# A change to a kernel

A Trainium2 kernel in Tile for eight cores. Each change is traced through the code before it is run; then its result is given, and at the end why.

## The inputs

From the reference program:

~~~python
D_MODEL = 1024
BATCH = 1
SEQ = 512
DEPTH = 2
CTX_LEN = 256
GRID_W = 64
SGU_HEADS = 4
SGU_HEAD_DIM = 64
SGU_W = SGU_HEADS * SGU_HEAD_DIM
CHUNK = 128
FNET_GROUPS = 4
FNET_GROUP_DIM = 64
FNET_W = FNET_GROUPS * FNET_GROUP_DIM
MLA_HEADS = 4
QK_NOPE_DIM = 128
QK_ROPE_DIM = 64
QK_DIM = QK_NOPE_DIM + QK_ROPE_DIM
V_DIM = 128
Q_LORA = 256
KV_LORA = 128
MLA_W = MLA_HEADS * V_DIM
Q_BLOCK = 128
ROPE_THETA = 10000.0
OFF_U = 0
OFF_V = OFF_U + SGU_W
OFF_F = OFF_V + SGU_W
OFF_Q = OFF_F + FNET_W
OFF_KV = OFF_Q + Q_LORA
OFF_KR = OFF_KV + KV_LORA
IN_W = OFF_KR + QK_ROPE_DIM
MIX_W = SGU_W + FNET_W + MLA_W
N_EXPERTS = 16
EC_FACTOR = 2
D_EXPERT = 512
EPS = 1e-6
kernel_name = "hybrid_dit_sgu_fnet_mla_ecmoe"
_drawn_inputs = setup_float32
def setup_float32(seed: int = 0) -> dict:
    key = jax.random.key(0)
    ks = jax.random.split(key, 22)
    def nrm(k, shape, scale):
        return jax.random.normal(k, shape, jnp.float32) * scale
    return {
        "x": nrm(ks[0], (BATCH, SEQ, D_MODEL), 1.0),
        "c": nrm(ks[1], (BATCH, D_MODEL), 1.0),
        "ctx": nrm(ks[2], (BATCH, CTX_LEN, D_MODEL), 1.0),
        "c_ctx": nrm(ks[3], (D_MODEL,), 1.0),
        "w_ada": nrm(ks[4], (DEPTH, D_MODEL, 6 * D_MODEL), 0.5 * D_MODEL ** -0.5),
        "b_ada": nrm(ks[5], (DEPTH, 6 * D_MODEL), 0.01),
        "w_in": nrm(ks[6], (DEPTH, D_MODEL, IN_W), D_MODEL ** -0.5),
        "sgu_norm": 1.0 + nrm(ks[7], (DEPTH, SGU_W), 0.01),
        "w_sgu": nrm(ks[8], (DEPTH, SGU_HEADS, CHUNK, CHUNK), CHUNK ** -0.5),
        "b_sgu": 1.0 + nrm(ks[9], (DEPTH, SGU_HEADS, CHUNK), 0.01),
        "q_lora_norm": 1.0 + nrm(ks[10], (DEPTH, Q_LORA), 0.01),
        "w_uq": nrm(ks[11], (DEPTH, Q_LORA, MLA_HEADS * QK_DIM), Q_LORA ** -0.5),
        "kv_lora_norm": 1.0 + nrm(ks[12], (DEPTH, KV_LORA), 0.01),
        "w_ukv": nrm(ks[13], (DEPTH, KV_LORA, MLA_HEADS * (QK_NOPE_DIM + V_DIM)), KV_LORA ** -0.5),
        "q_norm": 1.0 + nrm(ks[14], (DEPTH, QK_DIM), 0.01),
        "k_norm": 1.0 + nrm(ks[15], (DEPTH, QK_DIM), 0.01),
        "w_out": nrm(ks[16], (DEPTH, MIX_W, D_MODEL), MIX_W ** -0.5),
        "w_router": nrm(ks[17], (DEPTH, D_MODEL, N_EXPERTS), D_MODEL ** -0.5),
        "w_gate": nrm(ks[18], (DEPTH, N_EXPERTS, D_MODEL, D_EXPERT), D_MODEL ** -0.5),
        "w_up": nrm(ks[19], (DEPTH, N_EXPERTS, D_MODEL, D_EXPERT), D_MODEL ** -0.5),
        "w_down": nrm(ks[20], (DEPTH, N_EXPERTS, D_EXPERT, D_MODEL), D_EXPERT ** -0.5),
    }
def setup_float32(seed=0):
    import zlib
    import numpy as np
    out = dict(_drawn_inputs(seed))
    spreads = {}
    factors = {'ctx': 4.679,
     'b_ada': 4.495,
     'sgu_norm': 8.0,
     'b_sgu': 8.0,
     'q_lora_norm': 8.0,
     'kv_lora_norm': 8.0,
     'q_norm': 8.0,
     'k_norm': 8.0}
    for name, (base, spread) in spreads.items():
        noise = np.random.default_rng([zlib.crc32(name.encode()), seed]).standard_normal(out[name].shape)
        drawn = base * np.exp(spread * noise) if base else spread * noise
        out[name] = __import__('jax').numpy.asarray(drawn.astype(out[name].dtype))
    for name, factor in factors.items():
        out[name] = (out[name] * factor).astype(out[name].dtype)
    return out
def setup_inputs():
    return {k: jnp.asarray(v).astype(jnp.bfloat16) for k, v in setup_float32(0).items()}
~~~

## The kernel

This version passes the check below. Parts that the changes do not touch are left out, as marked.

~~~python
import numpy as np
import concourse.bass as bass
from concourse import mybir
F32, F16, BF, I32 = mybir.dt.float32, mybir.dt.float16, mybir.dt.bfloat16, mybir.dt.int32
ACT = mybir.ActivationFunctionType
ALU = mybir.AluOpType
AX = mybir.AxisListType
GROUPS = [list(range(8))]
CORES = ("core_a", "core_b", "hbm")
GC = 0.7978845608028654
def input_shard_spec():
    return {
# ... lines 13 to 20 left out
def _tables():
# ... lines 22 to 28 left out
    c5, s5 = dft(512, 512 ** -0.5)
# ... lines 30 to 59 left out
    for r in range(8):
        for g in range(2):
            for b in range(2):
                pos = np.full(64, r) if b == 0 else np.arange(64)
                for s in range(2):
                    rows = slice(g * 64 + b * 32 + s * 16, g * 64 + b * 32 + s * 16 + 16)
# ... lines 66 to 71 left out
def kernel(tc, ins, outs):
    nc = tc.nc
    V, S, G, PE = nc.vector, nc.scalar, nc.gpsimd, nc.tensor
# ... lines 75 to 80 left out
    with es:
        cst = es.enter_context(tc.sbuf_pool(name="cst", bufs=1))
# ... lines 83 to 85 left out
        w2 = es.enter_context(tc.sbuf_pool(name="w2", bufs=2))
        sm = es.enter_context(tc.sbuf_pool(name="sm", bufs=4))
        ps = es.enter_context(tc.psum_pool(name="ps", bufs=8))
        es.enter_context(tc.manual_schedule(engines={mybir.EngineType.PE, mybir.EngineType.SP, mybir.EngineType.Pool}))
        def bank(dt=F32):
            n = 512 if dt == F32 else 1024
            return ps.tile([128, n], dt, name="bank", tag="bank")
# ... lines 93 to 113 left out
        crow = cst.tile([16, 128], BF, name="crow")
        load(crow[0:8, :], ins["c"][0, :].rearrange("(t p) -> t p", p=128))
        load(crow[8:16, :], ins["c_ctx"][:].rearrange("(t p) -> t p", p=128))
        id32 = cst.tile([128, 128], F32, name="id32")
# ... lines 118 to 123 left out
        def load_u(l, gate=None):
            d = L[l]
            d["wukv"] = wp.tile([128, 4, 256], BF, name="wukv", tag="wukv")
            if gate is not None:
                G.tensor_copy(d["wukv"][0:1, 0, 0:1], gate)
# ... lines 129 to 131 left out
        def load_in(l, part, gate=None):
# ... lines 133 to 137 left out
            if gate is not None:
                G.tensor_copy(w[0:1, 0, 0:1], gate)
# ... lines 140 to 147 left out
        def load_n(l):
            d = L[l]
            d["sgn"] = st.tile([96, 256], BF, name=f"sgn{l}")
            load(d["sgn"][:], ins["sgu_norm"][l].partition_broadcast(96))
# ... lines 152 to 156 left out
        def load_out(l, half, gate=None):
            d = L[l]
            w = wp.tile([128, 4, 1024], BF, name="wout", tag=f"wout{half}")
            d[f"wout{half}"] = w
            if gate is not None:
                G.tensor_copy(w[0:1, 0, 0:1], gate)
            load(w[:], ins["w_out"][l].rearrange("(t p) f -> p t f", p=128)[:, half * 4:half * 4 + 4, :])
        def load_r(l):
            d = L[l]
            d["wr"] = st.tile([128, 8, 16], BF, name=f"wr{l}")
            load(d["wr"][:], ins["w_router"][l].rearrange("(t p) e -> p t e", p=128))
        def load_moe(l, e, which, gate=None):
            d = L[l]
            for w in which:
                nm, src = {"g": ("wg", ins["w_gate"]), "u": ("wu", ins["w_up"]), "d": ("wd", ins["w_down"])}[w]
                a = mp.tile([128, 4, 1024] if w == "d" else [128, 8, 512], BF, name=nm, tag=nm)
                if gate is not None:
                    G.tensor_copy(a[0:1, 0, 0:1], gate)
                    gate = None
                load(a[:], src[l, e].rearrange("(t p) f -> p t f", p=128))
                d[nm + str(e)] = a
# ... lines 178 to 180 left out
        vrow = cst.tile([10, 128], BF, name="vrow")
# ... lines 182 to 185 left out
        rrow = cst.tile([4, 64], BF, name="rrow")
        load(rrow[0:2, :], ins["q_norm"][:, 128:192])
        load(rrow[2:4, :], ins["k_norm"][:, 128:192])
        rope = cst.tile([128, 192], F32, name="rope")
        load(rope[:], tabs["rope"][bass.ds(pid, 1), :, :].rearrange("o p f -> (o p) f"))
        mhalf = cst.tile([128, 4], F32, name="mhalf")
        G.memset(mhalf[:], -0.5)
        ones = cst.tile([128, 1], BF, name="ones")
# ... lines 194 to 202 stand in the diff
            V.memset(oneh[:, h, h:h + 1], 1.0)
        qrz = [cst.tile([128, 2, 2, 128], F16, name=f"qrz{i}") for i in range(2)]
        for q in qrz:
            G.memset(q[:], 0.0)
        def stage_s(l):
            d = L[l]
            d["wst"] = st.tile([64, 4, 4, 128], BF, name="wst", tag="part1" if l == 0 else "rx4")
            G.memset(d["wst"][:], 0.0)
            if l == 0:
                d["wsct"] = st.tile([32, 4, 2, 128], BF, name="wsct", tag="vC")
                G.memset(d["wsct"][:], 0.0)
        stage_s(0)
        def gelu2(x, shape, tag):
            a = w2.tile(shape, F32, name="g_a", tag=tag + "a", bufs=1)
            S.activation(a[:], x, ACT.Square, scale=(0.044715 * GC) ** 0.5)
            V.scalar_tensor_tensor(a[:], a[:], GC, x, ALU.add, ALU.mult)
            S.activation(a[:], a[:], ACT.Tanh)
            V.scalar_tensor_tensor(a[:], a[:], 1.0, x, ALU.add, ALU.mult)
            return a
        def warm(n):
            b = bank()
            for _ in range(n):
                PE.matmul(b[:].rearrange("p (a f) -> p a f", a=4), id16[:], id16[:].unsqueeze(1).to_broadcast([128, 4, 128]), start=True, stop=True)
        def conds(nt):
            return [(0, 0, 64)] + ([(1, 64, 96)] if nt == 96 else [])
        def row_bcast(b, nt, eps):
            r = sm.tile([128, 1], F32, name="rcol", tag="rcol")
# ... lines 230 to 232 left out
            rsq = sm.tile([128, 1], F32, name="rsq", tag="rsq")
            G.tensor_tensor(rsq[0:nt, :], r[0:nt, :], r[0:nt, :], ALU.mult)
            rbs = w2.tile([128, 96], F32, name="rb", tag="rb")
            S.copy(rbs[:, 0:nt], b2[:, 0:nt])
# ... lines 237 to 245 left out
        def normalize(xv, rb, nt):
            t_ = w2.tile([128, 8, 96], F32, name="xn", tag="xn", bufs=1)
            for hb in range(2):
                V.tensor_tensor(t_[:, hb * 4:hb * 4 + 4, 0:nt], xv[hb], rb[0][:, 0:nt].unsqueeze(1).to_broadcast([128, 4, nt]), ALU.mult)
            return t_
        def modulate(xv, rb, mod, part, nt, lo, xn=None):
            t_ = xn
            if xn is None:
                t_ = w2.tile([128, 8, 96], F32, name="xn", tag="xn", bufs=1)
                for hb in range(2):
                    for t, c0, c1 in conds(nt):
                        sc = mod[:, (part + 1) * 8 + hb * 4:(part + 1) * 8 + hb * 4 + 4, t:t + 1].to_broadcast([128, 4, c1 - c0])
                        V.tensor_tensor(t_[:, hb * 4:hb * 4 + 4, c0:c1], xv[hb][:, :, c0:c1], sc, ALU.mult)
            hh = w2.tile([128, 8, 96], F16, name="hh", tag="hh", bufs=1)
            hl = w2.tile([128, 8, 96], F16, name="hl", tag="hl", bufs=1) if lo else None
            chunks = ((V, 0, 3), (G, 6, 8), (V, 3, 6))
            rb, rbs = rb[0], rb[1]
            for eng, a, z in chunks:
                h = t_[:, a:z, 0:nt]
                if xn is None:
                    eng.tensor_tensor(h, h, (rb if eng is V else rbs)[:, 0:nt].unsqueeze(1).to_broadcast([128, z - a, nt]), ALU.mult)
                else:
                    for t, c0, c1 in conds(nt):
                        sc = mod[:, (part + 1) * 8 + a:(part + 1) * 8 + z, t:t + 1].to_broadcast([128, z - a, c1 - c0])
                        eng.tensor_tensor(t_[:, a:z, c0:c1], t_[:, a:z, c0:c1], sc, ALU.mult)
                for t, c0, c1 in conds(nt):
                    sh = mod[:, part * 8 + a:part * 8 + z, t:t + 1].to_broadcast([128, z - a, c1 - c0])
                    o = t_ if lo else hh
                    eng.tensor_tensor(o[:, a:z, c0:c1], t_[:, a:z, c0:c1], sh, ALU.add)
                if lo:
                    S.copy(hh[:, a:z, 0:nt], h)
# ... lines 277 to 280 left out
        id_bf = cst.tile([128, 128], BF, name="id_bf")
        V.tensor_copy(id_bf[:], id32[:])
        id16 = cst.tile([128, 128], F16, name="id16")
        V.tensor_copy(id16[:], id32[:])
        csil = w2.tile([16, 128], F32, name="csil", tag="sqn64", bufs=1)
        S.activation(csil[:], crow[:], ACT.Tanh, scale=0.5)
        V.scalar_tensor_tensor(csil[:], csil[:], 1.0, crow[:], ALU.add, ALU.mult)
        cb = bank()
        PE.transpose(cb[:, 0:16], csil[:], id32[0:16, 0:16])
        chl = cst.tile([128, 8, 2, 2], F16, name="chl")
# ... lines 291 to 293 left out
        def ada_mine(l):
            bb = bank()
            brf = w2.tile([6, 128], F32, name="brf", tag="gu64a", bufs=1)
            S.copy(brf[:], brow[l][:])
            PE.transpose(bb[:, 0:6], brf[:], id32[0:6, 0:6])
            bcol = sm.tile([128, 6], F32, name="bcol", tag="bcol")
            S.copy(bcol[:], bb[:, 0:6])
# ... lines 301 to 307 left out
            V.tensor_tensor(mine[:], pv[:, :, 0, :], bcol[:].unsqueeze(2).to_broadcast([128, 6, 2]), ALU.add)
            V.tensor_tensor(mine[:], mine[:], pv[:, :, 1, :], ALU.add)
            return mine
        def ada_recv(cc, sem, mod, mine):
            inc = cc.remote_dma_broadcast_einops(mod[:].rearrange("p (r i) t -> p r (i t)", r=8), mine[:].rearrange("p i t -> p (i t)"),
                                                 remote_sem=sem, repeat="R p f -> S p R f")
            cc.wait_inc(sem, inc, acquire=[mod[:]])
        def ada_fix(mod):
            for part in (1, 4):
                V.tensor_scalar(mod[:, part * 8:part * 8 + 8, :], mod[:, part * 8:part * 8 + 8, :], 1.0, None, ALU.add)
# ... lines 318 to 328 left out
        with tc.collective(replica_groups=GROUPS, shared_outs=[mod[:]], sems=1) as cc:
            ada_recv(cc, cc.sems[0], mod, mine0)
# ... lines 331 to 333 left out
        sel = cst.tile([4, 384], F16, name="sel")
        load(sel[:], tabs["sel"][:, :])
        ind = cst.tile([4, 256], F16, name="ind")
        load(ind[:], tabs["ind"][:, :])
        dft = cst.tile([128, 640], F16, name="dft")
        load(dft[:], tabs["dft"][bass.ds(pid, 1), :, :].rearrange("o p f -> (o p) f"))
        fblk = cst.tile([128, 256], F16, name="fblk")
        load(fblk[:], tabs["fblk"][:, :])
# ... lines 342 to 347 stand in the diff
        S.copy(rrf[:, 0, :].rearrange("p (g f) -> p g f", g=2), rrow[:].unsqueeze(1).to_broadcast([4, 2, 64]))
        for g in range(2):
            dv = rrf[:, 1, g * 64:(g + 1) * 64].rearrange("p (b s i) -> p b s i", b=2, s=2)
            sv = rrow[:].rearrange("p (b s i) -> p b s i", b=2, s=2)
            for s in range(2):
                S.copy(dv[:, :, s, :], sv[:, :, 1 - s, :])
# ... lines 354 to 357 left out
        vcol = cst.tile([128, 20], F32, name="vcol")
        S.copy(vcol[:, 0:18], b[:, 0:18])
# ... lines 360 to 374 left out
        def prep_qr(l, eng):
            d = L[l]
            wqr = d["wqr"] = wp.tile([128, 2, 2, 256], BF, name="wqr", tag="wqr")
            for kt in range(2):
                qs = d["wuq"][:, kt, :, 128:192]
                eng.tensor_copy(wqr[:, kt, 0, :].rearrange("p (h f) -> p h f", h=4), qs)
                dv = wqr[:, kt, 1, :].rearrange("p (h b s i) -> p h b s i", h=4, b=2, s=2)
                sv = qs.rearrange("p h (b s i) -> p h b s i", b=2, s=2)
                for s in range(2):
                    eng.tensor_copy(dv[:, :, :, s, :], sv[:, :, :, 1 - s, :])
        def prep_u(l):
# ... lines 386 to 390 left out
            S.copy(wukT[:].rearrange("p h f -> p (h f)"), b[:, 0:512])
# ... lines 392 to 397 left out
        def prep_s(l):
# ... lines 399 to 401 left out
            for h in range(4):
                S.copy(wst[:, h, :, bass.ds((pids // 2) * 32, 32)], wv[:, h])
# ... lines 404 to 409 left out
            S.copy(wsT[:].rearrange("p h j f -> p (h j f)"), b[:])
            if l == 0:
                wsct = d["wsct"]
                wv = d["wsc"][:].rearrange("p h (q j) -> p h j q", j=2)
                for h in range(4):
                    S.copy(wsct[:, h, :, bass.ds((pids // 4) * 64, 64)], wv[:, h])
# ... lines 416 to 421 left out
                S.copy(wcT[:].rearrange("p h j f -> p (h j f)"), b[:, 0:256])
        def ag_rows(cc, sem, dst, src, p0, p1, j):
            inc = cc.remote_dma_broadcast_einops(dst[:], src[p0:p1, :].rearrange_multi_partition("(p j) f -> p j f", j=j),
                                                 remote_sem=sem, repeat="R p j f -> S (R p) j f")
            cc.wait_inc(sem, inc, acquire=[dst[:]])
        for l in range(2):
            last = l == 1
            d = L[l]
            TQ = 64 if last else 96
# ... lines 431 to 435 left out
            if l == 0:
                prep_qr(0, G)
# ... lines 438 to 440 left out
            tokk = st.tile([96, 128], F16, name="tokk", tag="tokk")
            rkm = st.tile([4, 2, 96], F16, name="rkm", tag="rkm")
            tokv = st.tile([96, 512], F16, name="tokv", tag="tokv")
# ... lines 444 to 447 left out
            vX = st.tile([128, 4, 512], F16, name="vX", tag="rx4")
            vC = st.tile([128, 2, 512], F16, name="vC", tag="vC")
            win1 = d["win1"]
            bvf, bu = bank(), bank()
            sets = [(0, 64)] + ([] if last else [(64, 32)])
            QA, QR, RQ = [], qrz, []
            cc_ = tc.collective(replica_groups=GROUPS, shared_outs=[aT[:], aK[:], kX[:], kC[:], vX[:]] + ([] if last else [vC[:]]), sems=6)
            cc = cc_.__enter__()
            s0, s1, s2, s3, s4, s5 = cc.sems
# ... lines 457 to 459 left out
            def proj(o, w, n):
                for i, hx in enumerate((hh, hl)):
                    for dt in range(8):
                        PE.matmul(o, w(dt), hx[:, dt, 0:n], start=dt == 0 and i == 0, stop=dt == 7 and i == 1)
# ... lines 464 to 470 stand in the diff
            proj(bkr[0][:, 0:96], lambda dt: d["wkr"][:, dt, 0:128], 96)
            bms = bank()
            PE.matmul(bms[0:96, 0:1], sqk[:], onesk[:], start=True, stop=True)
# ... lines 474 to 480 stand in the diff
            bks = bank()
            PE.transpose(bks[:, 0:96], bc(rkc0[:], [96, 128]), id32[0:96, 0:96])
            msgT = st.tile([128, 4, 96], F16, name="msgT", tag="msgT")
            ck = w2.tile([128, 96], F32, name="ck", tag="ck", bufs=1)
            V.tensor_tensor(kr[:, 1, :], bkr[1][:, 0:96], rt[:, 3, :], ALU.mult)
            V.tensor_tensor(ck[:], ckp[:], bks[:, 0:96], ALU.mult)
            V.tensor_tensor(kr[:, 0, :], kr[:, 0, :], kr[:, 1, :], ALU.add)
            V.tensor_copy(msgT[:, 0, :], ck[:])
            S.copy(msgT[:, 2, :], kr[:, 0, :])
# ... lines 490 to 492 left out
            i0 = cc.remote_dma_broadcast_einops(aT[:], msgT[:].rearrange("p a n -> p (a n)"), remote_sem=s0, repeat="R p f -> S p R f")
            cc.wait_inc(s0, i0, acquire=[aT[:]])
            qh = w2.tile([128, 2, 96], F16, name="qh", tag="qh", bufs=1)
            ql = w2.tile([128, 2, 96], F16, name="ql", tag="ql", bufs=1)
            sqp = w2.tile([128, 2, 96], BF, name="sqp", tag="sqp", bufs=1)
            def q_split(kt):
                col = vcol[:, l * 2 + kt:l * 2 + kt + 1]
                S.activation(qh[:, kt, 0:TQ], bq[kt][:, 0:TQ], ACT.Copy, scale=col)
                V.scalar_tensor_tensor(ql[:, kt, 0:TQ], bq[kt][:, 0:TQ], col, qh[:, kt, 0:TQ], ALU.mult, ALU.subtract)
            bkn = bank()
            for h in range(4):
                PE.matmul(bkn[:, h * 96:(h + 1) * 96], d["wukv"][:, h, 0:128], msgT[:, 0, :], start=True, stop=True)
            btk = bank(F16)
# ... lines 506 to 519 stand in the diff
            PE.matmul(brk[0:96, 0:4], sqr_[0:64, :], oneh[0:64, 4, :], start=False, stop=True)
            rkc = sm.tile([96, 4], F32, name="rkc", tag="rkc", bufs=1)
            S.copy(rkc[:], brk[0:96, 0:4])
            pw(rkc[:], rkc[:], 1e-6, False)
            bqn, bqr = bank(), bank()
            for h in range(4):
                k = 0
                for qx in (qh, ql):
                    for kt in range(2):
                        PE.matmul(bqn[:, h * 96:h * 96 + TQ], d["wuq"][:, kt, h, 0:128], qx[:, kt, 0:TQ], start=k == 0, stop=k == 3)
                        k += 1
            for o in range(2):
                for hp in range(2):
                    k = 0
                    for qx in (qh, ql):
                        for kt in range(2):
                            c0 = (o * 2 + hp) * 96
                            PE.matmul(bqr[:, c0:c0 + TQ], d["wqr"][:, kt, o, hp * 128:(hp + 1) * 128], qx[:, kt, 0:TQ], start=k == 0, stop=k == 3)
# ... lines 538 to 549 left out
            V.tensor_tensor(ra[:, :, 0:TQ], qrv[:, 0, :, :], rt[:, 0, 0:TQ].unsqueeze(1).to_broadcast([128, 2, TQ]), ALU.mult)
            V.tensor_tensor(rb_[:, :, 0:TQ], qrv[:, 1, :, :], rt[:, 1, 0:TQ].unsqueeze(1).to_broadcast([128, 2, TQ]), ALU.mult)
            V.tensor_tensor(ra[:, :, 0:TQ], ra[:, :, 0:TQ], rb_[:, :, 0:TQ], ALU.add)
            V.tensor_copy(rkm[:, 0, :], brf_[0:4, 0:96])
            V.tensor_tensor(rkm[:, 1, :], brf_[0:4, 0:96], rkm[:, 0, :], ALU.subtract)
            for kt in range(2):
                S.activation(sqp[:, kt, 0:TQ], bq[kt][:, 0:TQ], ACT.Square, scale=(192e-6 / 256) ** 0.5)
# ... lines 557 to 563 stand in the diff
            vf(range(0, 4))
            bqa = bank()
            for h in range(4):
                PE.matmul(bqa[:, h * 96:h * 96 + TQ], d["wukT"][:, h, :], nh[:, h, 0:TQ], start=True, stop=False)
                PE.matmul(bqa[:, h * 96:h * 96 + TQ], d["wukT"][:, h, :], nl[:, h, 0:TQ], start=False, stop=True)
            vf(range(4, 8))
            qav = bqa[:, 0:384].rearrange("p (h n) -> p h n", h=4)
            def q_final(si):
                c0, n = sets[si]
                qa = w2.tile([128, 2, 4, n], F16, name="qa", tag=f"qa{n}", bufs=1)
                S.copy(qa[:, 0, :, :], qav[:, :, c0:c0 + n])
                qr = qrz[si]
                parts = []
                for g in range(2):
                    rows = slice(g * 64, g * 64 + 64)
                    for hs in ((slice(0, 2),) if n == 64 else (slice(0, 1), slice(1, 2))):
                        cc0 = g * 64 if n == 64 else (2 * hs.start + g) * 32
                        parts.append((rows, hs, cc0))
                for rows, hs, cc0 in parts:
                    G.tensor_copy(qr[rows, hs, 0, cc0:cc0 + n], ra[rows, hs, c0:c0 + n])
                V.tensor_tensor(qa[:, 1, :, :], qav[:, :, c0:c0 + n], qa[:, 0, :, :], ALU.subtract)
                for rows, hs, cc0 in parts:
                    V.tensor_tensor(qr[rows, hs, 1, cc0:cc0 + n], ra[rows, hs, c0:c0 + n], qr[rows, hs, 0, cc0:cc0 + n], ALU.subtract)
                QA.append(qa)
            sqr = w2.tile([128, 2, 96], BF, name="sqr", tag="sqr", bufs=1)
            S.activation(sqr[:, :, 0:TQ], qrv[:, 0, :, :], ACT.Square)
            sqns = []
            for c0, n in sets:
                sqns.append(w2.tile([128, 4, n], BF, name="sqn", tag=f"sqn{n}", bufs=1))
# ... lines 593 to 597 left out
            def gelu_a(x, shape, tag):
                a = w2.tile(shape, F32, name="g_a", tag=tag + "a", bufs=1)
                S.activation(a[:], x, ACT.Square, scale=(0.044715 * GC) ** 0.5)
                V.scalar_tensor_tensor(a[:], a[:], GC, x, ALU.add, ALU.mult)
                S.activation(a[:], a[:], ACT.Tanh)
                return a
            def gelu_b(a, x):
                V.scalar_tensor_tensor(a[:], a[:], 1.0, x, ALU.add, ALU.mult)
            gvx, gux = bvf[0:TQ, 0:256], bu[:, 0:192].rearrange("p (f n) -> p f n", f=2)[:, :, 0:TQ]
            g2 = gelu_a(gvx, [TQ, 256], "gv")
            if not last:
                S.activation(sqns[1][:], qnv[:, :, 64:96], ACT.Square)
                q_final(1)
            gelu_b(g2, gvx)
            ssv = sm.tile([96, 2], F32, name="ssv", tag="ssv")
            junk = w2.tile([128, 512], BF, name="junk", tag="junk", bufs=1)
            S.activation(junk[0:TQ, 0:256], g2[:], ACT.Square, scale=1.0 / 16, accum_out=ssv[0:TQ, 0:1])
            S.copy(tokv[0:TQ, 256:512], bvf[0:TQ, 256:512])
            G.tensor_scalar(ssv[0:TQ, 1:2], ssv[0:TQ, 0:1], 4e-6, 4.0, ALU.add, ALU.mult)
            G.tensor_tensor(ssv[0:TQ, 1:2], ssv[0:TQ, 1:2], mhalf[0:TQ, 0:1], ALU.pow)
# ... lines 618 to 620 left out
            PT = [st.tile([128, 6, 256], F16, name="PTx", tag="PTx")]
            if not last:
                PT.append(st.tile([128, 2, 128], F16, name="PTc", tag="PTc"))
            class Job:
                pass
            def job(si, hp):
                J = Job()
                J.si, J.hp = si, hp
                J.blocks = [(0, 64, 0), (64, 32, 512)] if si == 0 else [(64, 32, 0)]
                J.W = 768 if si == 0 else 256
                return J
            def j_scores(J):
                hs = slice(2 * J.hp, 2 * J.hp + 2) if J.si == 0 else slice(0, 4)
                qa, qr = QA[J.si], QR[J.si]
                J.bk = []
                for c0, n, o in J.blocks:
                    bk = bank()
                    terms = [(qa[:, a, hs, :].rearrange("p h n -> p (h n)"), kTv[:, b, :, c0:c0 + n]) for a, b in ((0, 0), (1, 0), (0, 1))]
                    for p_ in ((J.hp,) if J.si == 0 else (0, 1)):
                        terms += [(qr[:, p_, a, :], kTv[:, 2 + b, :, c0:c0 + n]) for a, b in ((0, 0), (1, 0), (0, 1))]
                    for k, (a, b) in enumerate(terms):
                        PE.matmul(bk[:, 0:8 * n].rearrange("p (r n) -> p r n", r=8), a, b, start=k == 0, stop=k == len(terms) - 1)
                    J.bk.append(bk)
            def j_sel(J):
                sl = sel[:, J.hp * 128:(J.hp + 1) * 128] if J.si == 0 else sel[:, 256:384]
                J.rkb = []
                for c0, n, o in J.blocks:
                    brr = bank()
                    for a in range(2):
                        PE.matmul(brr[:, 0:8 * n].rearrange("p (r n) -> p r n", r=8), sl, rkv4[:, a, :, c0:c0 + n], start=a == 0, stop=a == 1)
                    rkb = w2.tile([128, 512], F32, name="rkb", tag="rkb", bufs=2)
                    S.copy(rkb[:, 0:8 * n], brr[:, 0:8 * n])
                    J.rkb.append(rkb)
            def j_max(J):
                J.sc = w2.tile([128, J.W], F32, name="sc", tag="sc768")
                J.mx = sm.tile([128, 3], F32, name="mx", tag="mx")
                for bi, (c0, n, o) in enumerate(J.blocks):
                    V.tensor_tensor_reduce(J.sc[:, o:o + 8 * n], J.bk[bi][:, 0:8 * n], J.rkb[bi][:, 0:8 * n], 1.0,
                                           -3e38 if bi == 0 else J.mx[:, 0:1], ALU.mult, ALU.max, J.mx[:, bi:bi + 1])
            def q_sums(si):
                c0, n = sets[si]
                sqn = sqns[si]
# ... lines 663 to 683 stand in the diff
            def j_exp(J):
                J.rqs = RQ[J.si][:, J.hp:J.hp + 1] if J.si == 0 else RQ[J.si][:, 0:1]
                V.scalar_tensor_tensor(J.mx[:, 2:3], J.mx[:, len(J.blocks) - 1:len(J.blocks)], -1.0, J.rqs, ALU.mult, ALU.mult)
                J.pr = w2.tile([128, J.W], F16, name="pr", tag=f"pr{J.W}")
                J.rs = sm.tile([128, 1], F32, name="rsum", tag="rsum")
                S.activation(J.pr[:], J.sc[:], ACT.Exp, bias=J.mx[:, 2:3], scale=J.rqs, accum_out=J.rs[:])
            def j_diag(J):
                ri = sm.tile([128, 1], F32, name="rinv", tag="rinv")
                V.reciprocal(ri[:], J.rs[:])
                J.dg = w2.tile([128, 128], F16, name="dg", tag="dg", bufs=3)
                V.tensor_scalar(J.dg[:], id16[:], ri[:], None, ALU.mult)
            def j_trans(J):
                tl = []
                if J.si == 0:
                    xj = J.pr[:, 0:512].rearrange("p (q j) -> p j q", j=4)
                    tl += [xj[:, j, :] for j in range(4)]
                    cv_ = J.pr[:, 512:768].rearrange("p (q j) -> p j q", j=2)
                else:
                    cv_ = J.pr[:, 0:256].rearrange("p (q j) -> p j q", j=2)
                tl += [cv_[:, j, :] for j in range(2)]
                bts = [bank(), bank()] if J.si == 0 else [bank()]
                for k, a in enumerate(tl):
                    PE.matmul(bts[k // 4][:, (k % 4) * 128:(k % 4 + 1) * 128], a, J.dg[:], start=True, stop=True)
                for i, b_ in enumerate(bts):
                    nk = min(4, len(tl) - 4 * i)
                    dst = PT[J.si][:, 4 * i:4 * i + nk, J.hp * 128:(J.hp + 1) * 128] if J.si == 0 else PT[J.si][:]
                    (S.copy if i == 0 else V.tensor_copy)(dst, b_[:, 0:nk * 128].rearrange("p (k n) -> p k n", k=nk))
# ... lines 711 to 738 stand in the diff
                    A, nj, wt = (vX, 4, d["wsT"]) if si == 0 else (vC, 2, d.get("wcT"))
                    for g in range(2):
                        h = ft * 2 + g
# ... lines 742 to 748 stand in the diff
            def fft1(ft):
                bf_ = bank()
                for j in range(4):
                    PE.matmul(bf_[:, 0:128], vX[:, j, 256 + ft * 128:384 + ft * 128], dft[:, j * 128:(j + 1) * 128], start=j == 0, stop=j == 3)
                if not last:
                    for j in range(2):
                        PE.matmul(bf_[:, 128:192], vC[:, j, 256 + ft * 128:384 + ft * 128], dft[:, 512 + j * 64:576 + j * 64], start=j == 0, stop=j == 1)
                fa = w2.tile([128, 192], F16, name="fa", tag="fa")
                S.copy(fa[:, 0:2 * TQ], bf_[:, 0:2 * TQ])
                bff.append(fa)
            def fft2(ft):
                bf2 = bank()
                for c0, n, o in [(0, 64, 0)] + ([] if last else [(64, 32, 128)]):
# ... lines 762 to 773 stand in the diff
                j_sel(Jc)
                qs = q_sums(1)
# ... lines 776 to 813 stand in the diff
            bo2 = [bank(), bank()]
            def out_mm(half, hb):
                w = d[f"wout{half}"]
                if half == 0:
                    PE.matmul(bo2[hb][:, 0:4 * TQ], id16[:], zero[:, 0:4 * TQ], start=True, stop=False)
# ... lines 819 to 824 left out
            def pv(si):
                c0, n = sets[si]
                bo = bank()
                keys = ([kX[:, j, :] for j in range(4)] if si == 0 else []) + [kC[:, j, :] for j in range(2)]
                N = 4 * n
                for k, kk in enumerate(keys):
                    PE.matmul(bo[:, 0:N], kk, PT[si][:, k, :], start=k == 0, stop=k == len(keys) - 1)
                ol = w2.tile([128, N], F16, name="ol", tag=f"ol{N}", bufs=1)
                V.tensor_copy(ol[:], bo[:, 0:N])
                ols.append(ol)
            def uv(si):
                c0, n = sets[si]
                N = 4 * n
                bv = bank()
                for h in range(4):
                    PE.matmul(bv[:, h * n:(h + 1) * n], d["wukv"][:, h, 128:256], ols[si][:, h * n:(h + 1) * n], start=True, stop=True)
                S.copy(mix[:, 4:8, c0:c0 + n], bv[:, 0:N].rearrange("p (h n) -> p h n", h=4))
            pv(0)
            if not last:
# ... lines 844 to 846 left out
            if not last:
# ... lines 848 to 853 left out
            souts = [gX[:], hX[:]] + ([] if last else [gC[:], hC[:]])
            cc_ = tc.collective(replica_groups=GROUPS, shared_outs=souts, sems=4)
            cc = cc_.__enter__()
            tmp = w2.tile([128, 8, 96], F32, name="tmp", tag="xn", bufs=1)
            sq = w2.tile([128, 8, 96], BF, name="sq", tag="sqb", bufs=1)
            for hb in range(2):
                out_mm(1, hb)
                hv = slice(hb * 4, hb * 4 + 4)
                ov = bo2[hb][:, 0:4 * TQ].rearrange("p (d n) -> p d n", d=4)
                for t, c0, c1 in conds(TQ):
# ... lines 864 to 872 stand in the diff
                V.tensor_tensor(xm[:, hv, 0:TQ], x1[:, hv, 0:TQ], scr[:, hv, 0:TQ], ALU.mult)
            b = bank()
            order = [4, 5, 6, 7, 0, 1, 2, 3]
            for dt in order:
                PE.matmul(b[0:TQ, 0:1], sq[:, dt, 0:TQ], onesd[:], start=dt == 4, stop=dt == 3)
            rr = sm.tile([128, 1], F32, name="rr", tag="rr")
            V.tensor_scalar(rr[0:TQ, :], b[0:TQ, 0:1], 1e-6, rb[2][0:TQ, :], ALU.add, ALU.mult)
            G.tensor_tensor(rr[0:TQ, :], rr[0:TQ, :], mhalf[0:TQ, 0:1], ALU.pow)
            bl = bank()
            for dt in order:
                PE.matmul(bl[0:TQ, 0:16], xm[:, dt, 0:TQ], d["wr"][:, dt, :], start=dt == 4, stop=dt == 3)
            bh = bank(F16)
            for dt in range(8):
                PE.transpose(bh[0:TQ, dt * 128:(dt + 1) * 128], xm[:, dt, 0:TQ], id16[:])
            lg = sm.tile([96, 16], F32, name="lg", tag="lg", bufs=1)
            V.scalar_tensor_tensor(lg[0:TQ, :], bl[0:TQ, 0:16], rr[0:TQ, :], shw[0:TQ, :], ALU.mult, ALU.add)
            nm = sm.tile([96, 1], F32, name="rnm", tag="rnm")
            V.tensor_reduce(nm[0:TQ, :], lg[0:TQ, :], axis=AX.X, op=ALU.max, negate=True)
            aff = st.tile([96, 16], F32, name="aff", tag="aff")
            asum = sm.tile([96, 1], F32, name="asum", tag="asum")
            S.activation(aff[0:TQ, :], lg[0:TQ, :], ACT.Exp, bias=nm[0:TQ, :], accum_out=asum[0:TQ, :])
            hs_ = st.tile([96, 1024], F16, name="hs", tag="hs")
            V.scalar_tensor_tensor(hs_[0:TQ, 0:512], bh[0:TQ, 0:512], rr[0:TQ, :], shr[0:TQ, 0:512], ALU.mult, ALU.add)
            V.reciprocal(asum[0:TQ, :], asum[0:TQ, :])
            V.tensor_scalar(aff[0:TQ, :], aff[0:TQ, :], asum[0:TQ, :], None, ALU.mult)
            V.scalar_tensor_tensor(hs_[0:TQ, 512:1024], bh[0:TQ, 512:1024], rr[0:TQ, :], shr[0:TQ, 512:1024], ALU.mult, ALU.add)
            ms.__exit__(None, None, None)
            s0, s1, s2, s3 = cc.sems
            for sem, dst, src, p0, p1, j in [(s0, gX, aff, 0, 64, 4), (s1, gC, aff, 64, 96, 2), (s2, hX, hs_, 0, 64, 4), (s3, hC, hs_, 64, 96, 2)]:
                if not (last and p0 == 64):
                    ag_rows(cc, sem, dst, src, p0, p1, j)
            cc_.__exit__(None, None, None)
# ... lines 905 to 912 left out
            jobs = [(gX, 4, 64, "x")] + ([] if last else [(gC, 2, 32, "c")])
            Ssel, Sgt, Sg = [], [], []
            rk_ = []
            for gt, nj, cap, nmx in jobs:
# ... lines 917 to 920 left out
                rows = []
                for e in (1, 0):
                    br = bank()
                    for j in range(nj):
                        PE.transpose(br[:, j * 128:(j + 1) * 128], own[:, j, e:e + 1].to_broadcast([128, 128]), id32[:])
                    rows.append(br)
                rk_.append((own, oneg, rows))
            warm(8)
            for (gt, nj, cap, nmx), (own, oneg, rows) in zip(jobs, rk_):
                N = nj * 128
                rank = st.tile([128, 2, nj], F32, name="rank" + nmx, tag="rank" + nmx)
                s_ = st.tile([128, nj, 2, cap], F16, name="ssel" + nmx, tag="tokv" if nmx == "x" else "sselc")
                for j in range(nj):
                    jk = w2.tile([128, 512], BF, name="jk", tag="junk", bufs=1)
                    S.activation(jk[:, 0:N], rows[0][:, 0:N], ACT.Sign, bias=oneg[:, j, 1:2], accum_out=rank[:, 1, j:j + 1])
                for j in range(nj):
                    jk = w2.tile([128, 512], BF, name="jk2", tag="sqb", bufs=1)
                    V.tensor_scalar(jk[:, 0:N], rows[1][:, 0:N], own[:, j, 0:1], None, ALU.is_gt, ALU.add, accum_out=rank[:, 0, j:j + 1])
                V.tensor_scalar(rank[:, 1, :], rank[:, 1, :], N - 1.0, 0.5, ALU.add, ALU.mult)
                for e in (0, 1):
                    V.tensor_tensor(s_[:, :, e, :], iota[:, 0:cap].unsqueeze(1).to_broadcast([128, nj, cap]),
                                    rank[:, e, :].unsqueeze(2).to_broadcast([128, nj, cap]), ALU.is_equal)
                sg = st.tile([128, nj, 2, cap], F16, name="sg" + nmx, tag="mix" if nmx == "x" else "sgc")
                oh = st.tile([128, nj, 2], F32, name="oh" + nmx, tag="oh" + nmx)
                G.tensor_scalar(oh[:], own[:], 0.5, None, ALU.mult)
                G.tensor_tensor(sg[:].rearrange("p j e c -> p (j e) c"), s_[:].rearrange("p j e c -> p (j e) c"),
                                oh[:].rearrange("p j e -> p (j e)").unsqueeze(2).to_broadcast([128, nj * 2, cap]), ALU.mult)
                Ssel.append(s_), Sg.append(sg)
            E = 64 if last else 96
# ... lines 950 to 1007 left out
            cc = tc.collective(replica_groups=GROUPS, shared_outs=[r[:] for r in rec] + ([] if last else [mod1[:]]), sems=2 if last else 3)
# ... lines 1009 to 1060 left out
        cc = tc.collective(replica_groups=GROUPS, shared_outs=[f[:] for f in fin], sems=2)
# ... lines 1062 to 1075 left out
~~~

## The check

Each version is built for the chip and then run in the instruction-level simulator with its race detector on. The run must end, and the outputs must be finite and agree with the reference within bounds. A version can fail by a data race, a semaphore race, a deadlock, NaN or inf, wrong values, a read of memory that it has not written, or a refusal by the build. The simulator fills memory that was never written with NaN and refuses most reads of bytes that still belong to an earlier tile. Tile gives a tile its slot at its first write; tiles of one tag take their slots in the order in which the code first writes them, while other ready work may be reordered; a deadlock over slots is found when the kernel is built.

## Change 1, to the kernel above

~~~diff
--- before.py
+++ after.py
@@ -194,9 +194,9 @@
         V.memset(ones[:], 1.0)
         onesd = cst.tile([128, 1], BF, name="onesd")
         V.memset(onesd[:], 1.0 / 1024)
-        onesk = cst.tile([128, 1], F32, name="onesk")
+        onesk = cst.tile([128, 1], BF, name="onesk")
         V.memset(onesk[:], 1.0 / 128)
-        oneh = cst.tile([128, 5, 4], F32, name="oneh")
+        oneh = cst.tile([128, 5, 4], BF, name="oneh")
         V.memset(oneh[:], 0.0)
         V.memset(oneh[:, 4, :], 1.0)
         for h in range(4):
@@ -342,6 +342,7 @@
         iota = cst.tile([128, 64], F32, name="iota")
         load(iota[:], tabs["iota"][:, :])
         load_r(0)
+        load_out(0, 0)
         vrf = w2.tile([10, 128], F32, name="vrf", tag="ol256", bufs=1)
         S.copy(vrf[:], vrow[:])
         rrf = w2.tile([4, 2, 128], F32, name="rrf", tag="junk", bufs=1)
@@ -464,7 +465,7 @@
             def proj_q(kt):
                 proj(bq[kt][:, 0:TQ], lambda dt: win0[:, dt, kt * 128:128 + kt * 128], TQ)
             proj(bkv[:, 0:96], lambda dt: win0[:, dt, 256:384], 96)
-            sqk = w2.tile([128, 96], F32, name="sqk", tag="sqk", bufs=1)
+            sqk = w2.tile([128, 96], BF, name="sqk", tag="sqk", bufs=1)
             S.activation(sqk[:], bkv[:, 0:96], ACT.Square)
             ckp = w2.tile([128, 96], F32, name="ckp", tag="ckp", bufs=1)
             S.activation(ckp[:], bkv[:, 0:96], ACT.Copy, scale=vcol[:, 8 + l:9 + l])
@@ -474,7 +475,7 @@
             rkc0 = sm.tile([96, 1], F32, name="rkc0", tag="rkc0")
             pw(rkc0[:], bms[0:96, 0:1], 1e-6)
             kr = w2.tile([128, 2, 96], F32, name="kr", tag="kr", bufs=1)
-            sqr_ = w2.tile([128, 96], F32, name="sqkr", tag="sqkr", bufs=1)
+            sqr_ = w2.tile([128, 96], BF, name="sqkr", tag="sqkr", bufs=1)
             V.tensor_tensor(kr[:, 0, :], bkr[0][:, 0:96], rt[:, 2, :], ALU.mult)
             S.activation(sqr_[:], bkr[0][:, 0:96], ACT.Square, scale=192 ** -0.5)
             proj(bkr[1][:, 0:96], lambda dt: d["wkr"][:, dt, 128:256], 96)
@@ -506,14 +507,14 @@
             PE.transpose(btk[0:96, 0:128], msgT[:, 0, :], id16[:])
             proj_q(1)
             q_split(0)
-            sqn_ = w2.tile([128, 4, 96], F32, name="sqkn", tag="sqkn", bufs=1)
+            sqn_ = w2.tile([128, 4, 96], BF, name="sqkn", tag="sqkn", bufs=1)
             S.activation(sqn_[:].rearrange("p h n -> p (h n)"), bkn[:, 0:384], ACT.Square, scale=192 ** -0.5)
             V.tensor_copy(tokk[:], btk[0:96, 0:128])
             q_split(1)
             ag_rows(cc, s1, kX, tokk, 0, 64, 4)
             ag_rows(cc, s2, kC, tokk, 64, 96, 2)
             if l == 0:
-                load_out(0, 0, tokk[0:1, 0:1])
+                load_out(0, 1, tokk[0:1, 0:1])
             brk = bank()
             for h in range(4):
                 PE.matmul(brk[0:96, 0:4], sqn_[:, h, :], oneh[:, h, :], start=h == 0, stop=False)
@@ -557,7 +558,14 @@
             i3 = cc.remote_dma_broadcast_einops(aK[:], rkm[:].rearrange("p a n -> p (a n)"), remote_sem=s3, repeat="R p f -> S p R f")
             cc.wait_inc(s3, i3, acquire=[aK[:]])
             if l == 0:
-                load_out(0, 1, rkm[0:1, 0, 0:1])
+                load_moe(0, 0, "g", rkm[0:1, 0, 0:1])
+            sqpe = []
+            for c0, n in sets:
+                hpb = 2 if n == 64 else 4
+                e_ = w2.tile([128, 2, hpb, n], BF, name="sqpe", tag=f"sqpe{n}", bufs=1)
+                for kt in range(2):
+                    G.tensor_copy(e_[:, kt], sqp[:, kt, c0:c0 + n].unsqueeze(1).to_broadcast([128, hpb, n]))
+                sqpe.append(e_)
             def vf(dts):
                 for dt in dts:
                     PE.matmul(bvf[0:TQ, :], hh[:, dt, 0:TQ], win1[:, dt, 256:768], start=dt == 0, stop=dt == 7)
@@ -663,21 +671,19 @@
                 nb = 2 if n == 64 else 1
                 hpb = 4 // nb
                 bq_ = bank()
-                brq, brh = bq_[:, 0:2], bq_[:, 2:4]
                 for b_ in range(nb):
-                    PE.matmul(brq[:, b_:b_ + 1], sqn[:, b_ * hpb:(b_ + 1) * hpb, :].rearrange("p h n -> p (h n)"), ones[:], start=True, stop=True)
+                    o = bq_[:, b_:b_ + 1]
+                    PE.matmul(o, sqn[:, b_ * hpb:(b_ + 1) * hpb, :].rearrange("p h n -> p (h n)"), ones[:], start=True, stop=False)
                     for hq in range(hpb):
                         h = b_ * hpb + hq
                         rows = slice((h % 2) * 64, (h % 2) * 64 + 64)
-                        o = brh[hq * n:(hq + 1) * n, b_:b_ + 1]
-                        for kt in range(2):
-                            PE.matmul(o, sqp[:, kt, c0:c0 + n], ones[:], start=kt == 0, stop=False)
-                        PE.matmul(o, sqr[rows, h // 2, c0:c0 + n], ones[rows, :], start=False, stop=True)
-                return nb, brq, brh
-            def q_scale(si, nb, brq, brh):
+                        PE.matmul(bq_[hq * n:(hq + 1) * n, b_:b_ + 1], sqr[rows, h // 2, c0:c0 + n], ones[rows, :], start=False, stop=False)
+                    for kt in range(2):
+                        PE.matmul(o, sqpe[si][:, kt].rearrange("p h n -> p (h n)"), ones[:], start=False, stop=kt == 1)
+                return nb, bq_
+            def q_scale(si, nb, bq_):
                 v1 = sm.tile([128, 2], F32, name="v1", tag=f"v1{nb}")
-                V.tensor_scalar(v1[:, 0:nb], brq[:, 0:nb], 192e-12, None, ALU.add)
-                V.tensor_tensor(v1[:, 0:nb], v1[:, 0:nb], brh[:, 0:nb], ALU.add)
+                V.tensor_scalar(v1[:, 0:nb], bq_[:, 0:nb], 192e-12, None, ALU.add)
                 rq = sm.tile([128, 2], F32, name="rq", tag=f"rq{nb}")
                 G.tensor_tensor(rq[:, 0:nb], v1[:, 0:nb], mhalf[:, 0:nb], ALU.pow)
                 RQ.append(rq)
@@ -711,28 +717,36 @@
             jobs_ = [job(0, 0), job(0, 1)] + ([] if last else [job(1, None)])
             J0, J1 = jobs_[0], jobs_[1]
             j_scores(J0)
+            V.scalar_tensor_tensor(tokv[0:TQ, 0:256], g2[:], ssv[0:TQ, 1:2], d["sgn"][0:TQ, :], ALU.mult, ALU.mult)
+            ag_rows(cc, s4, vX, tokv, 0, 64, 4)
+            if not last:
+                ag_rows(cc, s5, vC, tokv, 64, 96, 2)
+            cc_.__exit__(None, None, None)
+            if l == 0:
+                load_moe(0, 0, "ud", tokv[0:1, 0:1])
+                load_moe(0, 1, "gud")
+                load_r(1)
+            else:
+                load_moe(1, 0, "ud", tokv[0:1, 0:1])
+                load_moe(1, 1, "gud")
+            u2 = gelu_a(gux, [128, 2, TQ], f"gu{TQ}")
+            gelu_b(u2, gux)
+            j_sel(J0)
             j_scores(J1)
+            qs = q_sums(0)
+            j_max(J0)
+            q_scale(0, *qs)
+            j_sel(J1)
+            j_exp(J0)
+            j_max(J1)
+            j_exp(J1)
+            j_diag(J0)
             b = bank()
             nt = 96 if l == 0 else 64
             for ft in range(2):
                 PE.matmul(b[:, ft * 96:ft * 96 + nt], ind[:, ft * 128:(ft + 1) * 128], d["bs"][:, 0:nt], start=True, stop=True)
             bsT = d["bsT"] = st.tile([128, 2, 96], F32, name="bsT", tag="bsT")
             S.copy(bsT[:, :, 0:nt], b[:, 0:192].rearrange("p (f n) -> p f n", f=2)[:, :, 0:nt])
-            V.scalar_tensor_tensor(tokv[0:TQ, 0:256], g2[:], ssv[0:TQ, 1:2], d["sgn"][0:TQ, :], ALU.mult, ALU.mult)
-            ag_rows(cc, s4, vX, tokv, 0, 64, 4)
-            if not last:
-                ag_rows(cc, s5, vC, tokv, 64, 96, 2)
-            cc_.__exit__(None, None, None)
-            j_sel(J0)
-            qs = q_sums(0)
-            q_scale(0, *qs)
-            if l == 0:
-                load_moe(0, 0, "gud", tokv[0:1, 0:1])
-                load_moe(0, 1, "gud")
-                load_r(1)
-            else:
-                load_moe(1, 0, "ud", tokv[0:1, 0:1])
-                load_moe(1, 1, "gud")
             def sgu(ft):
                 bz = bank()
                 for si, (c0, n) in enumerate(sets):
@@ -742,7 +756,7 @@
                         for j in range(nj):
                             PE.matmul(bz[g * 64:g * 64 + 64, c0:c0 + n], A[:, j, h * 64:64 + h * 64], wt[:, h, j, :],
                                       start=j == 0, stop=j == nj - 1)
-                zt = w2.tile([128, 96], F32, name="zt", tag="sqk", bufs=1)
+                zt = w2.tile([128, 96], F32, name="zt", tag="zt", bufs=1)
                 V.tensor_tensor(zt[:, 0:TQ], bz[:, 0:TQ], d["bsT"][:, ft, 0:TQ], ALU.add)
                 V.tensor_tensor(mix[:, ft, 0:TQ], zt[:, 0:TQ], u2[:, ft, :], ALU.mult)
             bff = []
@@ -762,12 +776,6 @@
                     for a in range(2):
                         PE.matmul(bf2[:, c0:c0 + n], fblk[:, a * 128:(a + 1) * 128], bff[ft][:, o + a * n:o + a * n + n], start=a == 0, stop=a == 1)
                 V.tensor_copy(mix[:, 2 + ft, 0:TQ], bf2[:, 0:TQ])
-            j_max(J0)
-            j_sel(J1)
-            j_exp(J0)
-            j_max(J1)
-            j_exp(J1)
-            j_diag(J0)
             if not last:
                 Jc = jobs_[2]
                 j_scores(Jc)
@@ -776,38 +784,25 @@
                 q_scale(1, *qs)
             fft1(0)
             j_trans(J0)
-            j_diag(J1)
             if not last:
                 j_max(Jc)
                 j_exp(Jc)
+            j_diag(J1)
             fft1(1)
             j_trans(J1)
-            u2 = gelu_a(gux, [128, 2, TQ], f"gu{TQ}")
-            gelu_b(u2, gux)
+            if not last:
+                j_diag(Jc)
+                j_trans(Jc)
+            sgu(0)
+            sgu(1)
+            fft2(0)
+            fft2(1)
             sh16 = sm.tile([128, 8, 2], F16, name="sh16", tag="sh16", bufs=1)
             G.tensor_copy(sh16[:], mod[:, 24:32, :])
             scr = w2.tile([128, 8, 96], F32, name="scr", tag="sc768")
             for t, c0, c1 in conds(TQ):
                 G.tensor_tensor(scr[:, :, c0:c1], mod[:, 32:40, t:t + 1].to_broadcast([128, 8, c1 - c0]),
                                 rb[1][:, c0:c1].unsqueeze(1).to_broadcast([128, 8, c1 - c0]), ALU.mult)
-            bsr, bsw = bank(F16), bank()
-            shr = w2.tile([96, 1024], F16, name="shr", tag="rkb")
-            shw = sm.tile([96, 16], F32, name="shw", tag="shw", bufs=1)
-            for t, c0, c1 in conds(TQ):
-                for dt in range(8):
-                    shb = sh16[:, dt, t:t + 1].to_broadcast([128, c1 - c0])
-                    PE.transpose(bsr[c0:c1, dt * 128:(dt + 1) * 128], shb, id16[:])
-                for dt in range(8):
-                    PE.matmul(bsw[c0:c1, 0:16], sh16[:, dt, t:t + 1].to_broadcast([128, c1 - c0]), d["wr"][:, dt, :], start=dt == 0, stop=dt == 7)
-            if not last:
-                j_diag(Jc)
-                j_trans(Jc)
-            S.copy(shr[0:TQ, :], bsr[0:TQ, :])
-            S.copy(shw[0:TQ, :], bsw[0:TQ, 0:16])
-            sgu(0)
-            sgu(1)
-            fft2(0)
-            fft2(1)
             x1 = st.tile([128, 8, 96], F32, name="xT", tag="xT", bufs=2)
             zero = st.tile([128, 384], F16, name="zero", tag="tokv")
             G.memset(zero[:], 0.0)
@@ -864,9 +859,21 @@
                     g = mod[:, 16 + hb * 4:20 + hb * 4, t:t + 1].to_broadcast([128, 4, c1 - c0])
                     V.tensor_tensor(tmp[:, hv, c0:c1], ov[:, :, c0:c1], g, ALU.mult)
                 (G if hb == 0 else V).tensor_tensor(x1[:, hv, 0:TQ], tmp[:, hv, 0:TQ], xT[:, hv, 0:TQ], ALU.add)
+            bsr, bsw = bank(F16), bank()
+            shr = w2.tile([96, 1024], F16, name="shr", tag="rkb")
+            shw = sm.tile([96, 16], F32, name="shw", tag="shw", bufs=1)
+            for t, c0, c1 in conds(TQ):
+                for dt in range(8):
+                    shb = sh16[:, dt, t:t + 1].to_broadcast([128, c1 - c0])
+                    PE.matmul(bsw[c0:c1, 0:16], shb, d["wr"][:, dt, :], start=dt == 0, stop=dt == 7)
+                for dt in range(8):
+                    shb = sh16[:, dt, t:t + 1].to_broadcast([128, c1 - c0])
+                    PE.transpose(bsr[c0:c1, dt * 128:(dt + 1) * 128], shb, id16[:])
+            S.copy(shw[0:TQ, :], bsw[0:TQ, 0:16])
             for hb in (1, 0):
                 hv = slice(hb * 4, hb * 4 + 4)
                 S.activation(sq[:, hv, 0:TQ], x1[:, hv, 0:TQ], ACT.Square)
+            S.copy(shr[0:TQ, :], bsr[0:TQ, :])
             xm = w2.tile([128, 8, 96], F16, name="xm", tag="hh", bufs=1)
             for hb in (1, 0):
                 hv = slice(hb * 4, hb * 4 + 4)
~~~

### Trace

1. The diff, hunk by hunk.
 - `onesk`, `oneh`: F32 to BF.
 - `load_out(0, 0)` moves up after `load_r(0)` and loses its gate; tag `wout0`.
 - `sqk`, `sqr_`, `sqn_`: F32 to BF, same tags.
 - The tokk gate now guards `load_out(0, 1)`; the rkm gate now guards `load_moe(0, 0, "g")`.
 - New `sqpe64` and `sqpe32` tiles are filled on Pool from `sqp`.
 - `q_sums` puts everything in column `b_` of one bank; `q_scale` drops one add.
 - The score section is reordered; `u2` is computed earlier; the bsT matmuls come later.
 - `zt` leaves tag `sqk` for its own tag.
 - `bsr`, `bsw`, `shr`, `shw` move behind the output matmuls.

2. Dtypes. `PE.matmul(bms[0:96, 0:1], sqk[:], onesk[:]...)` now has two BF operands. `brk` takes `sqn_[:, h, :]` with `oneh[:, h, :]`, and `sqr_[0:64, :]` with `oneh[0:64, 4, :]`: BF with BF throughout. 1/128 and 1.0 are exact in bf16. The outputs stay fp32 in PSUM, where the Trainium skill places matmul accumulation.
 Could the rounding break the values? One square is off by at most 2^-9 relative, about 0.0008 rms. With about 64 effective terms of 192, the sum is off by about 1e-4, and the root by 5e-5. The norms have gain 8 each, so a score of 200 moves about 0.01. The q side already summed BF squares. That is a small residual risk at the router, not an evident failure.

3. `load_out(0, 0)`: the tile is `wp.tile(..., tag="wout0")`, and `d["wout0"]` is set before `out_mm(0, …)` reads it. `load_out(0, 1)` sets `wout1` before `out_mm(1, hb)`. Both halves are loaded once. Who else might use those tags beforehand is not printed.

4. The gate for wg: `G.tensor_copy(a[0:1, 0, 0:1], gate)` reads `rkm[0:1, 0, 0:1]`, which `V.tensor_copy(rkm[:, 0, :], ...)` wrote. The remote broadcast also only reads rkm. At l=0, "g" of expert 0 is followed by "ud" and then "gud" of expert 1, so wg0, wu0, wd0, wg1, wu1, wd1 each appear once. At l=1 the calls are the former ones, with wg of expert 0 loaded in unprinted lines as before.

5. `sqpe`. For (0,64): hpb=2, tile [128,2,2,64]. For (64,32): hpb=4, tile [128,2,4,32]. Each kt slice is filled, from `sqp[:, kt, c0:c0+n]` repeated over heads. The ACT Squares writing columns 0:TQ stand earlier, so 64 at l=1 and 96 at l=0 are covered. Pool reads and writes SBUF only, so the operands are legal. With bufs=1, the l=1 write waits for the l=0 matmuls, all earlier on PE. Every byte the matmuls read has a writer.

6. `q_sums`, si=0: nb=2, hpb=2.
 - b_=0: `start=True` over [128,1] overwrites column 0 with the nope sums; rows 0:64 add sqr partitions 0:64 (h=0), rows 64:128 add partitions 64:128 (h=1); then two `sqpe` matmuls add the eps term to all 128 rows and stop.
 - b_=1: its `start=True` clears has_written over the whole 2 KiB bank. Does that destroy column 0? The Trainium skill's PSUM page says only bits are cleared, not data, and column 0 receives no further matmul. Column 1 is overwritten, then h=2 and h=3 add to it.
 - si=1: nb=1, hpb=4, rows 0, 32, 64, 96, each one whole quadrant, M=32. The opener set the bits of column 0 in all four quadrants, so the adds accumulate.
 Row tiles: h even uses rows 0:64, h odd rows 64:128, and neighbours of different row tiles write different quadrants. The K=128 matmuls stand around them as a full-array mode. The page's collision measurement concerns different row tiles of one tiling mode in one bank × quadrant; these do not meet there.

7. `q_scale` adds 192e-12 to `bq_[:, 0:nb]`. Formerly this was brq + 192e-12 + brh; the column now holds brq + brh. `return nb, bq_` matches `q_scale(si, nb, bq_)`, and both calls use `*qs`. RQ[0] is appended before `j_exp(J0)` and RQ[1] before `j_exp(Jc)`.

8. Bank slots, eight. A pessimistic count from j_scores(J0): bu 1, J0.bk 2, brr 2, J1.bk 2, bq_ 1, so 8. Can PE wait on something behind itself? bu is freed by `u2`, which needs only bu. The brr banks are freed by `S.copy` to rkb. J0.bk is freed by `j_max(J0)`, needing rkb and the J0 banks, all produced earlier. For j_sel(J1) the two rkb slots return after that same j_max. No arrow points to a later PE instruction, so there is no cycle.

9. Other slots. `sc768` with two bufs: J0 slot 0, J1 slot 1, Jc after j_exp(J0), scr after j_exp(J1); Pool's wait for scr rests on ACT work that needs no later Pool instruction. RQ's pow stands before scr on Pool. `dg` has 3 bufs for three jobs. `rkb` for shr comes after every j_max. `gu{TQ}a` holds u2 until sgu.

10. Early reads. `u2` reads bu after the left-out matmul lines; all PE lines between the new and old place are printed and none writes bu. `sgu` now follows u2, bsT and the vX exchange. `ag_rows` on s4 and s5 still follows the `tokv[0:TQ, 0:256]` write and the `tokv[..., 256:512]` copy. The collective's exit now precedes `j_scores(J1)`, whose aT carries its acquired wait. Each semaphore keeps one increment source and one wait.

11. The router block. `sh16` is written on Pool before; `scr` too. `bsr`/`bsw` are written after `out_mm(1, hb)`, with bo2 holding two banks, and then b, bl and bh, within eight. `bsw[0:64]` and `bsw[64:96]` are separate quadrants, so the second start does not clear the first. `shw` and `shr` are copied before `lg` and `hs_` read them.

12. Space: sqk −192, sqkr −192, sqkn −768, oneh −40, zt +384, sqpe +1024, about +216 bytes a partition; the full total cannot be formed from the printed lines.

13. Weighing. No certain fault appears. The riskiest new access is the shared accumulation column; `start=True` over all 128 rows before the partial-row adds closes it. What remains is the BF precision and the unseen space margin. The forecast is a pass.

Verdict before the run: it passes the check (chance of passing: 82 in 100).

### Result

The version passed the check.

## Why change 1 passed

A near version deadlocked:

~~~text
concourse.bass_interp.DeadlockException: Deadlock detected!
Tile rkb_800 (needed by I-801, InstTensorCopy from kernel.py::660) is waiting for a slot of tag 'rkb' (without tag= or offset=, a tile's tag is its name) of pool 'w2' (bufs=2); all of that tag's slots are held by rkb_757, rkb_762.
Tile bank_837 (needed by I-838, InstMatmult from kernel.py::658) is waiting for a slot of tag 'bank' (without tag= or offset=, a tile's tag is its name) of pool 'ps' (bufs=8); all of that tag's slots are held by bank_717, bank_724, bank_764, bank_771, bank_797, bank_802, bank_823, bank_832.
[cut]
~~~

From that version to this one:

~~~diff
--- before.py
+++ after.py
@@ -675,10 +675,10 @@
                     o = bq_[:, b_:b_ + 1]
                     PE.matmul(o, sqn[:, b_ * hpb:(b_ + 1) * hpb, :].rearrange("p h n -> p (h n)"), ones[:], start=True, stop=False)
-                    for kt in range(2):
-                        PE.matmul(o, sqpe[si][:, kt].rearrange("p h n -> p (h n)"), ones[:], start=False, stop=False)
                     for hq in range(hpb):
                         h = b_ * hpb + hq
                         rows = slice((h % 2) * 64, (h % 2) * 64 + 64)
-                        PE.matmul(bq_[hq * n:(hq + 1) * n, b_:b_ + 1], sqr[rows, h // 2, c0:c0 + n], ones[rows, :], start=False, stop=hq == hpb - 1)
+                        PE.matmul(bq_[hq * n:(hq + 1) * n, b_:b_ + 1], sqr[rows, h // 2, c0:c0 + n], ones[rows, :], start=False, stop=False)
+                    for kt in range(2):
+                        PE.matmul(o, sqpe[si][:, kt].rearrange("p h n -> p (h n)"), ones[:], start=False, stop=kt == 1)
                 return nb, bq_
             def q_scale(si, nb, bq_):
@@ -777,16 +777,4 @@
                         PE.matmul(bf2[:, c0:c0 + n], fblk[:, a * 128:(a + 1) * 128], bff[ft][:, o + a * n:o + a * n + n], start=a == 0, stop=a == 1)
                 V.tensor_copy(mix[:, 2 + ft, 0:TQ], bf2[:, 0:TQ])
-            j_max(J0)
-            j_sel(J1)
-            j_exp(J0)
-            j_max(J1)
-            j_exp(J1)
-            j_diag(J0)
-            if not last:
-                Jc = jobs_[2]
-                j_scores(Jc)
-                j_sel(Jc)
-                qs = q_sums(1)
-                q_scale(1, *qs)
             if not last:
                 Jc = jobs_[2]
~~~

The easiest place to break was slot traffic around the reordered scores. `rkb` has two slots, and `j_sel(J0)` takes both. `j_sel(J1)` can write its first `rkb` only after one of J0's two is released, which needs the last `j_max(J0)` to have read it. In the passing version `j_max(J0)` is called once, before `j_sel(J1)`, so its reads free both slots and J0's score banks.

The near version kept the old block as well, with a second `j_max(J0)` after the first `j_max(J1)`. That later reader kept J0's tiles held. The numbers in the message fit a count of the tiles and instructions in the printed calls: `rkb_757` and `rkb_762` are J0's, with `bank_717` and `bank_724` as `J0.bk`, and `rkb_800`, J1's first, waited for one of the two `rkb` slots. The second `j_max(J0)` could not run ahead: its new `sc` tile shares tag `sc768` with J1's, and tiles of one tag are first written in code order, while J1's `sc` needs `rkb_800`. The bank line is a consequence: by the same count `bank_837` is the second `brr` of the repeated `j_sel(J1)`, where PE found all eight banks held.

The deciding rule is release after all accessors, with first writes in code order; the message names the held slots. The reordered `q_sums` matmuls also differ, but the message does not name them. The near version's deadlock was found at build, so nothing reached a chip.

The trace in hindsight. The forecast was right. Step 8 decided it: "the two rkb slots return after that same j_max", which holds because each job's `j_max` is now called once.

Step 2 is false in "off by at most 2^-9 relative, about 0.0008 rms": bf16 rounding reaches 2^-8, with an rms about twice the stated one, so the later figures double to roughly 2e-4, 1e-4 and 0.02. Its "about 64 effective terms" is 192/3, which holds for entries that are about normal; the step does not show that they are.

Step 10 is false in "one increment source": each of eight cores adds 2 to every receiver, 16 in all.

The pass settles the precision and space doubts for this check only. Steps 3, 4 and 12 rested partly on left-out lines.

To carry over. When a block of pipeline stages is moved earlier, check that the old copy is gone: a second late reader of a tile keeps its slot held, and a later tile of the same tag may need that slot before the reader can run.
